# A change to a kernel

A Trainium2 kernel in raw Bass. Each change is traced through the code before it is run; then its result is given, and at the end why.

## The inputs

From the reference program:

~~~python
D_MODEL = 1024
BATCH = 1
SEQ = 1024
DEPTH = 1
HEAD_DIM = 64
A_GROUPS = ((128, 1), (512, 4), (2048, 16))
A_HEADS = 4
A_QKV_COLS = len(A_GROUPS) * 3 * A_HEADS * HEAD_DIM
A_OUT = A_HEADS * HEAD_DIM
B_Q_HEADS = 8
B_KV_HEADS = 2
B_GROUP = B_Q_HEADS // B_KV_HEADS
B_WINDOW = 128
B_Q_COLS = B_Q_HEADS * HEAD_DIM
B_KV_COLS = B_KV_HEADS * HEAD_DIM
M_HEADS = 4
M_HEAD_DIM = 128
M_Q_COLS = M_HEADS * M_HEAD_DIM
MEM_LEN = 256
IN_SPLITS = (A_QKV_COLS,
             A_QKV_COLS + B_Q_COLS,
             A_QKV_COLS + B_Q_COLS + B_KV_COLS,
             A_QKV_COLS + B_Q_COLS + 2 * B_KV_COLS)
IN_COLS = IN_SPLITS[-1] + M_Q_COLS
N_BRANCH = 3
D_FF = 2816
CONV_WIDTH = 3
ROPE_THETA = 500000.0
ROPE_DIM_FRAC = 4
BLOCK = 128
EPS = 1e-6
kernel_name = 'hybrid_dilated_swa_memory_convffn'
_drawn_inputs = setup_inputs
def setup_inputs(seed: int = 0) -> dict:
    key = jax.random.key(seed)
    ks = jax.random.split(key, 32)
    f32 = jnp.float32
    L = DEPTH
    def w(k, shape, fan_in):
        return jax.random.normal(k, shape, f32) * (fan_in ** -0.5)
    def gain(k, shape):
        return 1.0 + 0.02 * jax.random.normal(k, shape, f32)
    positions = (jax.random.randint(ks[2], (BATCH, 1), 0, 1024, dtype=jnp.int32)
                 + jnp.arange(SEQ, dtype=jnp.int32)[None, :])
    return {
        'x': jax.random.normal(ks[0], (BATCH, SEQ, D_MODEL), f32),
        'mem': jax.random.normal(ks[1], (BATCH, MEM_LEN, D_MODEL), f32),
        'positions': positions,
        'attn_norm': gain(ks[3], (L, D_MODEL)),
        'w_in': w(ks[4], (L, D_MODEL, IN_COLS), D_MODEL),
        'a_q_norm': gain(ks[5], (L, len(A_GROUPS), HEAD_DIM)),
        'a_k_norm': gain(ks[6], (L, len(A_GROUPS), HEAD_DIM)),
        'b_q_norm': gain(ks[7], (L, HEAD_DIM)),
        'b_k_norm': gain(ks[8], (L, HEAD_DIM)),
        'b_sinks': jax.random.normal(ks[9], (L, B_Q_HEADS), f32),
        'mem_norm': gain(ks[10], (L, D_MODEL)),
        'w_mem_kv': w(ks[11], (L, D_MODEL, 2 * M_Q_COLS), D_MODEL),
        'm_q_norm': gain(ks[12], (L, M_HEAD_DIM)),
        'm_k_norm': gain(ks[13], (L, M_HEAD_DIM)),
        'w_o_a': w(ks[14], (L, A_OUT, D_MODEL), A_OUT),
        'w_o_b': w(ks[15], (L, B_Q_COLS, D_MODEL), B_Q_COLS),
        'w_o_m': w(ks[16], (L, M_Q_COLS, D_MODEL), M_Q_COLS),
        'w_gate': w(ks[17], (L, D_MODEL, N_BRANCH * D_MODEL), D_MODEL),
        'b_gate': 0.01 * jax.random.normal(ks[18], (L, N_BRANCH * D_MODEL), f32),
        'w_out': w(ks[19], (L, D_MODEL, D_MODEL), D_MODEL),
        'ffn_norm': gain(ks[20], (L, D_MODEL)),
        'w_up': w(ks[21], (L, D_MODEL, 2 * D_FF), D_MODEL),
        'conv_w': w(ks[22], (L, CONV_WIDTH, 2 * D_FF), CONV_WIDTH),
        'conv_b': 0.01 * jax.random.normal(ks[23], (L, 2 * D_FF), f32),
        'w_down': w(ks[24], (L, D_FF, D_MODEL), D_FF),
    }
def setup_inputs(seed=0):
    import zlib
    import numpy as np
    out = dict(_drawn_inputs(seed))
    spreads = {}
    factors = {'attn_norm': 8.0,
     'a_q_norm': 8.0,
     'a_k_norm': 8.0,
     'b_q_norm': 8.0,
     'b_k_norm': 8.0,
     'b_sinks': 55.203,
     'mem_norm': 8.0,
     'm_q_norm': 8.0,
     'm_k_norm': 8.0,
     'b_gate': 33.767,
     'ffn_norm': 10.677,
     'conv_b': 20.917}
    for name, (base, spread) in spreads.items():
        noise = np.random.default_rng([zlib.crc32(name.encode()), seed]).standard_normal(out[name].shape)
        drawn = base * np.exp(spread * noise) if base else spread * noise
        out[name] = jnp.asarray(drawn.astype(out[name].dtype))
    for name, factor in factors.items():
        out[name] = (out[name] * factor).astype(out[name].dtype)
    return out
~~~

## The kernel

This version passes the check below. Parts that the changes do not touch are left out, as marked.

~~~python
import math
from collections import namedtuple
from contextlib import ExitStack
import concourse.bass as bass
import numpy as np
from concourse import mybir
F32 = mybir.dt.float32
F32R = mybir.dt.float32r
I32 = mybir.dt.int32
ALU = mybir.AluOpType
ACT = mybir.ActivationFunctionType
AX = mybir.AxisListType
P = 128
EPS = 1e-6
MASKED = 1e30
START_MIN = 3e38
ROPE_THETA = 500000.0
ROT = 16
HALF = ROT // 2
STAGES = [
# ... lines 21 to 29 left out
KIND = [STAGES[s][0] for s, _ in JOBS]
# ... lines 31 to 102 left out
for _j in range(NJ + LAG + 1):
    _pairs = [n for n, (j, _) in enumerate(PAIRS) if j == _j - LAG]
# ... lines 105 to 116 left out
def parts(j):
# ... lines 118 to 126 left out
    total = sum(cost[p] for p, _ in order)
    steps, run, k = [], 0, 0
    for part, slice_ in order:
        run += cost[part]
        ended = []
        while k < 8 and 8 * run >= (k + 1) * total:
            ended.append(k)
            k += 1
# ... lines 135 to 141 stand in the diff
    last = "b" if KIND[j] in B_BEHIND else "a"
    done = []
    for part, k, ended in parts(j):
        done += [8 * (JOBS[j][0] + 1) + k] if part == last else []
        if step in ended:
            return done
        if ended:
            done = []
# ... lines 150 to 153 left out
def layer(nc, x, mem, positions, attn_norm, w_in, a_q_norm, a_k_norm, b_q_norm, b_k_norm, b_sinks,
          mem_norm, w_mem_kv, m_q_norm, m_k_norm, w_o_a, w_o_b, w_o_m, w_gate, b_gate, w_out,
          ffn_norm, w_up, conv_w, conv_b, w_down, out):
    S, D = x.shape[1], x.shape[2]
# ... lines 158 to 164 left out
    with ExitStack() as whole:
        def sb(name, shape, dt=F32, ctx=whole):
            return ctx.enter_context(nc.sbuf_tensor(name, shape, dt))
        def sem(name):
            return whole.enter_context(nc.semaphore(name))
        ps = whole.enter_context(nc.psum_tensor("ps", [P, 8, 512], F32))
        act_hi = sb("act_hi", [P, NK, S], F32R)
        act_lo = sb("act_lo", [P, NK, S], F32R)
        ident = sb("ident", [P, P])
        ident_ready = sem("ident_ready")
# ... lines 175 to 191 left out
        input_projections(nc, x_t, mem_t, positions, attn_norm, w_in, a_q_norm, a_k_norm, b_q_norm,
                          b_k_norm, b_sinks, mem_norm, w_mem_kv, m_q_norm, m_k_norm, w_gate, w_raw, first_gate,
                          first_gate_in, stats_dram, factor_dram, ps, act_hi, act_lo, ident, ident_ready, half_power, attn_out,
                          mem_parts, gathered_odd)
        with ExitStack() as middle:
# ... lines 197 to 221 left out
            ffn = feed_forward(nc, sem, w_up, w_down, out_t, ps, act_hi, act_lo, attn_out, attn_lo, staging, taps, ffn_area,
                               late_slot, f_hi, f_lo, t_all, s1_odd, f_in, edge, blocks)
            gates_and_outputs(nc, x_t, w_gate, b_gate, w_o_a, w_o_b, w_o_m, w_out, ffn_norm, conv_w, conv_b, w_up, ps,
                              act_hi, act_lo, ident, half_power, attn_out, attn_hi, attn_lo, first_gate, first_gate_in,
# ... lines 226 to 238 left out
def input_projections(nc, x_t, mem_t, positions, attn_norm, w_in, a_q_norm, a_k_norm, b_q_norm, b_k_norm,
                      b_sinks, mem_norm, w_mem_kv, m_q_norm, m_k_norm, w_gate, w_raw, first_gate, first_gate_in, stats_dram, factor_dram, ps, act_hi, act_lo,
                      ident, ident_ready, half_power, attn_out, mem_parts, gathered_odd):
    NK, S = act_hi.shape[1], act_hi.shape[2]
    NX = 10
    inv_d = 1.0 / (NK * P)
    with ExitStack() as ctx:
        def sb(name, shape, dt=F32):
            return ctx.enter_context(nc.sbuf_tensor(name, shape, dt))
        def sem(name):
            return ctx.enter_context(nc.semaphore(name))
# ... lines 250 to 256 left out
        rope_cos = sb("rope_cos", [P, 3, 8, ROT])
        rope_sin = sb("rope_sin", [P, 3, 8, ROT])
# ... lines 259 to 270 left out
        prob = sb("prob", [P, 4, 2, 256])
        prob_t = sb("prob_t", [P, 2, 2, 2, P])
        square = sb("square", [P, 640])
        qk = sb("qk", [P, 2, 640])
        rope_a = sb("rope_a", [P, 10, ROT])
        rope_b = sb("rope_b", [P, 10, ROT])
        head_ss = sb("head_ss", [P, 2, 10])
        head_rstd = sb("head_rstd", [P, 2, 10])
        small = sb("small", [P, 2, 20])
        parity = sb("parity", [P, 2])
        pos_i = sb("pos_i", [P, 3, 8], I32)
# ... lines 282 to 287 stand in the diff
        x_in = [sem(f"x_in{n}") for n in range(6)]
        pos_in, const_in = sem("pos_in"), sem("const_in")
        masks_built = sem("masks_built")
# ... lines 291 to 297 stand in the diff
        proj_done, sq_done, ss_done, rstd_done, normed, roped = (
            sem(n) for n in ("proj_done", "sq_done", "ss_done", "rstd_done", "normed", "roped"))
        v_done, turned, q_done, k_done = (sem(n) for n in ("v_done", "turned", "q_done", "k_done"))
        scored, min_done, exp_done, prob_done, prob_turned, prob_copied, pv_done, o_done, sink_gap, sink_exp = (
            sem(n) for n in ("scored", "min_done", "exp_done", "prob_done", "prob_turned", "prob_copied",
                             "pv_done", "o_done", "sink_gap", "sink_exp"))
        stats_out, stats_in, shift_ready, shift_exp, factors_ready, factors_out, factor_used = (
            sem(n) for n in ("stats_out", "stats_in", "shift_ready", "shift_exp", "factors_ready",
# ... lines 306 to 310 left out
        PB, TQ, SC, PT, OB = 2, 3, 4, 6, 7
        def proj_a(j):
            return ps[:, j % 2, :]
        proj_b = ps[:, PB, 0:256]
        def x_half(n, h):
            return ps[:, (SC + h, PT + h)[n % 2] if n < 4 else TQ, :]
        scores = ps[:, SC:SC + 2, :].rearrange("p e (u n) -> p u e n", u=2)
        prob_turn = ps[:, PT, :].rearrange("p (e b n) -> p e b n", e=2, b=2)
# ... lines 319 to 335 left out
            return attn_out[:, (first - 4) // 2, 512 * (first % 2):512 * (first % 2 + pieces)]
        def x_parts(n):
            if n < 8:
                return act_hi[:, :, n * P:(n + 1) * P], act_lo[:, :, n * P:(n + 1) * P]
            return tuple(mem_parts[:, p + n - 8, :].rearrange("p (k n) -> p k n", n=P) for p in (2, 0))
        def x_split(eng, n):
            even = sum(x_low_on_pool(m) for m in range(n))
            if even:
                eng.wait_ge(x_lo_pool, even)
            eng.wait_ge(x_lo_dve, n - even)
        def x_low_on_pool(n):
            return n % 2 == 0 and n > 0
        def x_low(eng, n):
            eng.wait_ge(x_hi, n + 1)
            hi, lo = x_parts(n)
            eng.tensor_tensor(lo, x_slot[n].rearrange("p (k n) -> p k n", n=P), hi.bitcast(F32), ALU.subtract
                              ).then_inc(x_lo_pool if x_low_on_pool(n) else x_lo_dve, 1)
        def w_split(eng, n):
            on_pool, on_dve = low_count(n)
            eng.wait_ge(w_lo_pool, on_pool)
            if on_dve:
                eng.wait_ge(w_lo_dve, on_dve)
        def w_low(eng, n):
            na, nb = STAGES[n // 8][4:6]
            eng.wait_ge(w_hi_done, n + 1)
            eng.tensor_tensor(w_lo[:, n % 8, 0:na + nb], raw(n)[:, 0:na + nb],
                              w_hi[:, n % 8, 0:na + nb].bitcast(F32), ALU.subtract
                              ).then_inc(w_lo_pool if low_on_pool(n) else w_lo_dve, 1)
# ... lines 364 to 381 left out
        def count_b(n):
            return sum(KIND[j] == "B" for j, _ in PAIRS[:n])
        def count_bm(n):
            return sum(KIND[j] != "A" for j, _ in PAIRS[:n])
        def prob_of(n, u):
            return prob[:, 2 * (n % 2) + u, :, :]
# ... lines 388 to 396 left out
        def _(sp):
            def load_x(n):
                sp.dma_start(x_slot[n], x_t[n] if n < 8 else mem_t[n - 8]).then_inc(x_in[X_GROUP[n]], 16)
            def load_slice(n):
                kind, _, _, col, na, nb, _ = STAGES[n // 8]
                src = w_mem_kv if kind in ("memk", "memv") else w_in
                k = n % 8
                if raw_before(n) is not None:
# ... lines 405 to 418 stand in the diff
                                     (384, b_q_norm[0]), (448, b_k_norm[0]), (512, m_q_norm[0]), (640, m_k_norm[0])):
                        sp.dma_start(gains[:, off:off + src.shape[0]], src.partition_broadcast(P)).then_inc(const_in, 16)
                    sp.dma_start(neg_sink[:, :], b_sinks[0].partition_broadcast(P)).then_inc(const_in, 16)
# ... lines 422 to 434 stand in the diff
            load_constants()
            for n in range(4, 8):
                load_x(n)
            def reorder_stats():
                sp.wait_ge(exp_done, 2 * pairs_before(last_job_of[3] + 1))
                sp.dma_start(stats_dram[0].rearrange("(t p) c -> p t c", p=P), stats[:, 0]).then_inc(stats_out, 16)
                for b in range(2):
                    sp.dma_start(stats_dram[1].rearrange("(b i r) c -> b i r c", b=2, r=4)[b],
# ... lines 443 to 458 left out
            for n in range(8, 8 * len(STAGES)):
# ... lines 460 to 473 left out
                load_slice(n)
            for q in (4, 5):
                load_factors(q)
            w_split(sp, 8 * len(STAGES) - 1)
            sp.dma_start(first_gate, w_gate[0].rearrange("(k p) n -> p k n", p=P)[:, :, 0:P]).then_inc(first_gate_in, 16)
        @block.gpsimd
        def _(pool):
            chain = [0]
            def link(ins):
# ... lines 483 to 501 stand in the diff
                link(pool.tensor_scalar(row_rstd[:, n:n + 1], row_sums[:, n:n + 1], inv_d, EPS, ALU.mult, ALU.add))
                pool.tensor_tensor(row_rstd[:, n:n + 1], row_rstd[:, n:n + 1], half_power[:, 0:1],
                                   ALU.pow).then_inc(x_rstd, 1)
            def norm_and_rope(j):
                s, t = JOBS[j]
                kind, order, g = STAGES[s][:3]
                if kind not in QK_KINDS:
# ... lines 509 to 512 left out
                link(pool.tensor_scalar(head_rstd[:, i % 2, 0:nh], head_ss[:, i % 2, 0:nh], 1.0 / dh, EPS,
                                        ALU.mult, ALU.add))
# ... lines 515 to 522 left out
                for h0, h1, off in parts:
                    ins = pool.tensor_tensor(buf[:, h0:h1, :], buf[:, h0:h1, :],
                                             gains[:, off:off + dh].unsqueeze(1).to_broadcast([P, h1 - h0, dh]), ALU.mult)
# ... lines 526 to 530 left out
                if kind == "A" and g == 0 and t == 0:
                    pool.wait_ge(rope_ready, 1)
                cos = rope_cos[:, order, t, :].unsqueeze(1).to_broadcast([P, nh, ROT])
                sin = rope_sin[:, order, t, :].unsqueeze(1)
                link(pool.tensor_tensor(rope_a[:, 0:nh, :], buf[:, :, 0:ROT], cos, ALU.mult))
                link(pool.tensor_tensor(rope_b[:, 0:nh, 0:HALF], buf[:, :, HALF:ROT],
                                        sin[:, :, 0:HALF].to_broadcast([P, nh, HALF]), ALU.mult))
                link(pool.tensor_tensor(rope_b[:, 0:nh, HALF:ROT], buf[:, :, 0:HALF],
                                        sin[:, :, HALF:ROT].to_broadcast([P, nh, HALF]), ALU.mult))
                pool.tensor_tensor(buf[:, :, 0:ROT], rope_a[:, 0:nh, :], rope_b[:, 0:nh, :],
                                   ALU.add).then_inc(roped, 1)
            def gather_low(j):
                gather_from(pool, j)
# ... lines 544 to 552 stand in the diff
            for j in range(NJ + LAG + 1):
                if 0 <= j - 1 < NJ:
                    norm_and_rope(j - 1)
                if 4 <= j + 3 < NX:
                    x_rms(j + 3)
                if j == 1:
                    x_low(pool, 2)
                if 4 <= j + 2 < NX and j % 2 == 0:
                    x_low(pool, j + 2)
                if strided(j + 1):
                    gather_low(j + 1)
        @block.scalar
        def _(act):
            def x_high(n):
                act.wait_ge(x_gained, 2 * n + 2)
                if n == 8:
                    x_split(act, 4)
                act.activation(x_parts(n)[0], x_slot[n].rearrange("p (k n) -> p k n", n=P), ACT.Copy).then_inc(x_hi, 1)
            chain = [0]
            def link(ins):
                chain[0] += 1
                ins.then_inc(act_chain, 1)
                act.wait_ge(act_chain, chain[0])
            def x_square(n):
                act.wait_ge(x_in[X_GROUP[n]], 16 * X_GROUP.count(X_GROUP[n]))
# ... lines 578 to 586 stand in the diff
                if n >= 8:
                    act.wait_ge(w_used, n - 7)
                act.activation(w_hi[:, n % 8, 0:na + nb], raw(n)[:, 0:na + nb], ACT.Copy).then_inc(w_hi_done, 1)
            def squares(j):
                kind = KIND[j]
                act.wait_ge(proj_done, j + 1)
                if kind in QK_KINDS:
                    i = count(QK_KINDS, j)
# ... lines 595 to 614 left out
            def copy_q(j):
# ... lines 616 to 623 left out
                scale = -(1.0 / math.sqrt(128 if kind == "M" else 64))
                act.activation(q_ring[:, j % RQ, 0:nb, :], ps[:, TQ, :].rearrange("p (b n) -> p b n", n=P)[:, 0:nb, :],
                               ACT.Copy, scale=scale).then_inc(q_done, 1)
            def exps(n):
# ... lines 628 to 630 left out
                for u in range(2):
# ... lines 632 to 634 left out
                    for e in range(2):
                        low, total = unit_stats(n, u, e)
                        src = scores[:, u, e, :] if kind == "M" else prob_of(n, u)[:, e, c0:256]
                        ins = act.activation(prob_of(n, u)[:, e, c0:256], src, ACT.Exp, bias=low, scale=-1.0, accum_out=total)
                        if e == 0:
                            link(ins)
                    ins.then_inc(exp_done, 1)
                if kind == "B":
                    act.wait_ge(sink_gap, count_b(n) + 1)
                    act.activation(small[:, n % 2, 8:12], small[:, n % 2, 8:12], ACT.Exp).then_inc(sink_exp, 1)
            def copy_probs(n, u):
                c0 = 0 if has_prev(PAIRS[n][0]) else 1
                act.wait_ge(prob_turned, 2 * n + u + 1)
# ... lines 648 to 661 stand in the diff
            x_square(3)
            for j in range(NJ + LAG + 1):
                if 0 <= j - 1 < NJ:
                    squares(j - 1)
                for n in released(j - 1, 7):
                    cast_slice(n)
# ... lines 668 to 674 stand in the diff
                    if k in step_slices(j):
                        n = steps_before(j) + step_slices(j).index(k)
                        at(copy_probs, n - 1, 0)
                        at(exps, n)
                    if k in second_turns(j):
                        at(copy_probs, steps_before(j) + second_turns(j)[k] - 1, 1)
                    if j == 1 and k in (1, 5):
                        x_high(2 if k == 1 else 3)
# ... lines 683 to 692 left out
        def _(dve):
            chain = [0]
            def link(ins):
                chain[0] += 1
                ins.then_inc(dve_chain, 1)
                dve.wait_ge(dve_chain, chain[0])
            def x_scale(n):
                dve.wait_ge(x_rstd, n + 1)
                dve.tensor_scalar(x_slot[n], x_slot[n], row_rstd[:, n:n + 1], None, ALU.mult).then_inc(x_scaled, 1)
            def x_gain(n, h):
                dve.wait_ge(x_turned, 2 * n + h + 1)
                if n == 0:
                    dve.wait_ge(gain_ready, 1)
# ... lines 706 to 753 stand in the diff
                    return
                i = count(QK_KINDS, j)
                nh, dh = {"memk": (4, 128), "A": (8, 64), "B": (10, 64), "M": (4, 128)}[kind]
                dve.wait_ge(sq_done, i + 1)
                if i >= 2:
                    dve.wait_ge(rstd_done, i - 1)
                dve.tensor_reduce(head_ss[:, i % 2, 0:nh], square[:, 0:nh * dh].rearrange("p (h d) -> p h d", d=dh),
                                  AX.X, ALU.add).then_inc(ss_done, 1)
            def normalise(j):
# ... lines 763 to 774 left out
                if kind == "B":
                    dve.wait_ge(v_done, count(V_KINDS, j + 1))
                    link(dve.tensor_tensor(buf[:, 0:ha, :].rearrange("p (u e) d -> p e u d", e=2),
                                           proj_a(j).rearrange("p (e u d) -> p e u d", e=2, d=dh),
                                           head_rstd[:, i % 2, 0:ha].rearrange("p (e u) -> p e u", e=2).unsqueeze(3)
                                           .to_broadcast([P, 2, 4, dh]), ALU.mult))
                else:
                    ins = dve.tensor_tensor(buf[:, 0:ha, :], proj_a(j).rearrange("p (h d) -> p h d", d=dh), rstd[:, 0:ha, :], ALU.mult)
                if kind == "B":
                    ins = dve.tensor_tensor(buf[:, ha:nh, :], proj_b[:, 0:P].rearrange("p (h d) -> p h d", d=dh),
                                            rstd[:, ha:nh, :], ALU.mult)
# ... lines 786 to 788 left out
            def copy_k(j):
# ... lines 790 to 795 left out
                bank = ps[:, TQ, :].rearrange("p (b n) -> p b n", n=P)
# ... lines 797 to 805 left out
            def minima(n):
# ... lines 807 to 812 left out
                if kind == "M":
                    dve.tensor_reduce(small[:, n % 2, 0:4].rearrange("p (u e) -> p u e", u=2), scores, AX.X, ALU.min
# ... lines 815 to 819 left out
                for u in range(2):
                    for e in range(2):
                        low, _ = unit_stats(n, u, e)
# ... lines 823 to 836 left out
            def divide(n):
# ... lines 838 to 847 left out
                for u in range(2):
                    for e in range(2):
                        i = 16 + 2 * u + e
                        ins = dve.tensor_scalar(prob_of(n, u)[:, e, c0:256], prob_of(n, u)[:, e, c0:256],
                                                small[:, n % 2, i:i + 1], None, ALU.mult)
# ... lines 853 to 855 left out
            def copy_out(n):
# ... lines 857 to 860 left out
                dve.tensor_copy(attn_out[:, rows[0]:rows[1], t * P:(t + 1) * P],
                                ps[:, OB, 0:P * (rows[1] - rows[0])].rearrange("p (u n) -> p u n", n=P)).then_inc(o_done, 1)
            def merge_factors():
# ... lines 864 to 879 left out
                for g in range(3):
                    link(dve.tensor_tensor(f[:, g], e[:, g], sums[g], ALU.mult))
# ... lines 882 to 884 left out
                for g in range(3):
                    ins = dve.tensor_tensor(f[:, g], e[:, g], total, ALU.mult)
# ... lines 887 to 889 left out
            def merge_use(m):
# ... lines 891 to 894 left out
                if g == 0:
                    dve.tensor_tensor(dst, rows, dst, ALU.mult).then_inc(factor_used, 1)
                    dve.wait_ge(factor_used, m + 1)
                    return
                src = attn_out[:, 2 * g + pair, :]
                if g == 1:
                    src = src.rearrange("p (r b i) -> p b i r", r=4, b=2)[:, half]
                    rows, dst = (a.rearrange("p (i r) -> p i r", r=4) for a in (rows, dst))
                else:
                    src = src.rearrange("p (t i) -> p i t", t=8)[:, half * 64:(half + 1) * 64]
                    rows, dst = (a.rearrange("p (i t) -> p i t", t=8) for a in (rows, dst))
                dve.tensor_tensor(src, rows, src, ALU.mult).then_inc(factor_used, 1)
# ... lines 907 to 937 stand in the diff
                    x_gain(j + 2, 0)
                if 0 <= j - 1 < NJ and 0 not in step_slices(j):
                    normalise(j - 1)
                for k in range(8):
                    if k in step_slices(j):
                        n = steps_before(j) + step_slices(j).index(k)
                        at(minima, n)
                        at(copy_out, n - 2)
# ... lines 946 to 948 left out
                        kind = KIND[j - LAG] if j - LAG < NJ else None
                        if kind in ("B", "M") and k == step + DIVIDE_BEHIND[kind]:
                            at(divide, steps_before(j) + step_slices(j).index(step))
                    if k == 0 and 0 in step_slices(j) and 0 <= j - 1 < NJ:
                        normalise(j - 1)
                    if k == 3 and j == 1:
                        for h in range(2):
# ... lines 956 to 963 stand in the diff
                        x_scale(j + 3)
                    if 0 <= j - 1 < NJ and k == turn_at(j - 1)[KIND[j - 1] == "B"]:
                        copy_k(j - 1)
                    for n in released(j, k) if k < 7 else []:
                        w_low(dve, n)
                if j == merge_from:
                    merge_factors()
# ... lines 971 to 976 stand in the diff
                pe.wait_ge(x_scaled, n + 1)
                if n == 1:
                    pe.wait_ge(gain_ready, 1)
                elif n in (2, 3):
                    pe.wait_ge(x_gained, 2 * n - 4 + h + 1)
                elif n >= 4 and h == 0:
                    bank_free(n - 3, 0)
                elif n >= 4:
                    pe.wait_ge(x_gained, 2 * n + 1)
                for k in range(4):
                    ins = pe.transpose(x_half(n, h)[:, k * P:(k + 1) * P], x_slot[n][:, (4 * h + k) * P:(4 * h + k + 1) * P],
                                       ident[:])
# ... lines 989 to 994 stand in the diff
                n = 8 * s + k
                if part == "a" and k == 0:
                    if kind in ("memk", "memv"):
                        x_split(pe, NX - 1 + t)
                    elif s == 0:
                        x_split(pe, t + 1)
                    if strided(j):
# ... lines 1002 to 1033 left out
            def turn(j, batch):
# ... lines 1035 to 1042 left out
                bank = ps[:, TQ, :].rearrange("p (b n) -> p b n", n=P)
                buf = qk[:, i % 2, :]
                if kind == "B" and batch == 1:
                    ins = pe.transpose(bank[:, 0, :], buf[:, 512:640], ident[:])
                else:
                    for b in range(4):
                        ins = pe.transpose(bank[:, b, :], buf[:, b * P:(b + 1) * P], ident[:])
# ... lines 1050 to 1078 left out
            def turn_probs(n, u):
# ... lines 1080 to 1086 left out
                for e in range(2):
                    for b in range(0 if has_prev(j) else 1, 2):
                        ins = pe.transpose(prob_turn[:, e, b, :], prob_of(n, u)[:, e, b * P:(b + 1) * P], ident[:])
                ins.then_inc(prob_turned, 1)
            def weigh_values(n):
# ... lines 1092 to 1099 left out
                for u in range(2):
                    for e in range(2):
                        for b in range(first, 2):
                            if kind == "M":
                                h = 2 * u + e
                                value = v_mem[:, b, h * P:(h + 1) * P]
                                dst = ps[:, OB, h * P:(h + 1) * P]
                            else:
                                c = 64 * (2 * u + e if kind == "A" else e)
                                value = v_ring[:, (j - 1 + b) % RK, c:c + 64]
                                dst = ps[64 * e:64 * e + 64, OB, u * P:(u + 1) * P]
# ... lines 1111 to 1180 left out
def gates_and_outputs(nc, x_t, w_gate, b_gate, w_o_a, w_o_b, w_o_m, w_out, ffn_norm, conv_w, conv_b, w_up, ps,
                      act_hi, act_lo, ident, half_power, attn_out, attn_hi, attn_lo, first_gate, first_gate_in,
# ... lines 1183 to 1189 left out
    HALF = [slice(0, 512), slice(512, 1024)]
    with ExitStack() as ctx:
        def sem(name):
            return ctx.enter_context(nc.semaphore(name))
# ... lines 1194 to 1210 left out
        def turned(t):
            return ps[:, 4 + 2 * (t % 2):6 + 2 * (t % 2), :].rearrange("p b n -> p (b n)")
# ... lines 1213 to 1242 left out
        def gate_bank(p, i):
            return ps[:, gate_product(p, i) % 8, :]
# ... lines 1245 to 1260 left out
        def _(sp):
# ... lines 1262 to 1299 left out
            with nc.allow_non_contiguous_dma(reason="one bias or gain per partition"):
# ... lines 1301 to 1361 left out
        def _(act):
# ... lines 1363 to 1500 left out
            act.activation(taps[:].rearrange("p j n -> p (j n)"), ps[:, 0, 0:4 * TAPS], ACT.Copy).then_inc(edge.taps_ready, 1)
            ffn.scalar(act)
        @block.gpsimd
        def _(pool):
# ... lines 1505 to 1559 left out
            for t in range(NT):
# ... lines 1561 to 1565 left out
                pool.tensor_scalar(rstd[:, t:t + 1], sums[:, t:t + 1], 1.0 / D, EPS, ALU.mult, ALU.add).then_inc(x1_rs, 1)
# ... lines 1567 to 1576 left out
        def _(dve):
# ... lines 1578 to 1689 left out
            def weigh(f, b, half):
# ... lines 1691 to 1697 left out
                dve.tensor_tensor(dst, ps[:, 4 + at % 4, :], gate[:, GATE_AT[b], HALF[half]], ALU.mult).then_inc(weighed, 1)
# ... lines 1699 to 1711 left out
            def gained(t):
# ... lines 1713 to 1715 left out
                dve.tensor_tensor(ffn.transposed(t), turned(t).rearrange("p (k n) -> p k n", n=P),
                                  gain.unsqueeze(2).to_broadcast([P, NK, P]), ALU.mult).then_inc(x1_gained, 1)
# ... lines 1718 to 1720 left out
            for n, (t, half) in enumerate(SUMS):
# ... lines 1722 to 1725 left out
                dve.tensor_tensor(dst, ps[:, n % 4, :], dst, ALU.add).then_inc(x1_done, 1)
# ... lines 1727 to 1733 left out
                dve.tensor_scalar(staged[:, t % 2, :], x1[:, t, :], rstd[:, t:t + 1], None, ALU.mult).then_inc(x1_scaled, 1)
# ... lines 1735 to 1737 left out
        def _(pe):
# ... lines 1739 to 1787 left out
            for f in range(NK):
                for b in range(BR):
# ... lines 1790 to 1794 left out
                    for half in range(2):
# ... lines 1796 to 1800 left out
                        for i in range(tiles):
                            for m, (w, a) in enumerate(((o_hi, attn_hi), (o_hi, attn_lo), (o_lo, attn_hi))):
                                ins = pe.matmul(ps[:, 4 + at % 4, :], w[:, i0 + i, :], a[:, t0 + i, HALF[half]],
                                                start=(i == 0 and m == 0), stop=(i == tiles - 1 and m == 2))
                        ins.then_inc(out_summed, 1)
            def turn(t):
# ... lines 1807 to 1809 left out
                for k in range(NK):
                    ins = pe.transpose(turned(t)[:, k * P:(k + 1) * P], staged[:, t % 2, k * P:(k + 1) * P], ident[:])
                ins.then_inc(x1_turned, 1)
            def share(n, k):
                t, half = SUMS[n]
                slot = WO_SLOT[half * NK + k]
                for i, (a, w) in enumerate(((act_hi, 0), (act_hi, 1), (act_lo, 0))):
                    ins = pe.matmul(ps[:, n % 4, :], a[:, k, t * P:(t + 1) * P], wo[:, slot, w, :],
# ... lines 1818 to 1838 left out
            for j in range(4):
                ins = pe.transpose(ps[:, 0, j * TAPS:(j + 1) * TAPS], taps_raw[:, j, :], ident[0:TAPS, 0:TAPS])
# ... lines 1841 to 1847 left out
def feed_forward(nc, sem, w_up, w_down, out_t, ps, act_hi, act_lo, attn_out, attn_lo, staging, taps, ffn_area, late_slot,
                 f_hi, f_lo, t_all, s1_odd, f_in, edge, blocks):
    NK, S, NT = act_hi.shape[1], act_hi.shape[2], 8
    FT = w_down.shape[1] // P
    H = S // 2
    HALF = [slice(0, H), slice(H, S)]
# ... lines 1854 to 1900 left out
    def bank(p, i):
        return ps[:, bank_of(p, i), :]
# ... lines 1903 to 1912 left out
        if part in PARTS:
# ... lines 1914 to 2060 left out
    def t_sums(dve, t):
        x2, x1 = transposed(t), transposed(t - 4)
        own = attn_out[:, t, :].rearrange("p (k n) -> p k n", n=P)
# ... lines 2064 to 2067 left out
        dve.tensor_tensor(own[:, 4:NK], x2[:, 4:NK], x2[:, 0:4], ALU.subtract).then_inc(edge.t_made, 1)
        dve.tensor_tensor(own[:, 0:4], x2[:, 0:4], x1[:, 0:4], ALU.subtract).then_inc(edge.t_made, 1)
        dve.wait_ge(edge.t_made, at + 2)
        dve.tensor_tensor(x1[:, 0:4], own[:, 4:NK], x1[:, 0:4], ALU.add).then_inc(edge.t_made, 1)
# ... lines 2072 to 2078 left out
    def scalar(act):
# ... lines 2080 to 2103 left out
        def own_tap(p, e):
# ... lines 2105 to 2118 left out
            act.activation(conv[:, e, :], u(p)[:, e, :], ACT.Identity, scale=taps[:, 2, feature:feature + 1],
# ... lines 2120 to 2219 left out
    def vector(dve):
        def other_taps(p, e):
# ... lines 2222 to 2224 left out
            dve.scalar_tensor_tensor(out=dst[:, 1:S], in0=src[:, 0:S - 1], scalar=taps[:, 1, feature:feature + 1],
                                     in1=dst[:, 1:S], op0=ALU.mult, op1=ALU.add).then_inc(tapped, 1)
            dve.wait_ge(tapped, at + 1)
            dve.scalar_tensor_tensor(out=dst[:, 2:S], in0=src[:, 0:S - 2], scalar=taps[:, 0, feature:feature + 1],
                                     in1=dst[:, 2:S], op0=ALU.mult, op1=ALU.add).then_inc(tapped, 1)
        def product(p):
            dve.wait_ge(silu_done, p + 1)
            dve.wait_ge(tapped, 4 * p + 2)
            dve.tensor_tensor(conv[:, 0, :], conv[:, 0, :], conv[:, 1, :], ALU.mult).then_inc(z_done, 1)
# ... lines 2234 to 2266 left out
        def add(h, i):
# ... lines 2268 to 2272 left out
            dve.tensor_tensor(dst, ps[:, BANK[i], :], dst, ALU.add).then_inc(y_added, 1)
# ... lines 2274 to 2342 left out
    def tensor(pe):
# ... lines 2344 to 2371 left out
        def share(h, k, i):
# ... lines 2373 to 2376 left out
            for n, (a, b) in enumerate(((0, 0), (0, 1), (1, 0))):
                ins = pe.matmul(ps[:, BANK[i], :], z[a], w[b][:, HALF[half]],
# ... lines 2379 to 2403 left out
_INS = ['x', 'mem', 'positions', 'attn_norm', 'w_in', 'a_q_norm', 'a_k_norm', 'b_q_norm', 'b_k_norm', 'b_sinks',
# ... lines 2405 to 2424 left out
~~~

## The check

Each version is built for the chip and then run in the instruction-level simulator with its race detector on. The run must end, and the outputs must be finite and agree with the reference within bounds. A version can fail by a data race, a semaphore race, a deadlock, NaN or inf, wrong values, a read of memory that it has not written, or a refusal by the build. The simulator fills memory that was never written with NaN and refuses most reads of bytes that still belong to an earlier tile. The race detector takes semaphore waits and drains, with what follows from them, as order. Queue order serves between TensorE's matmuls and transposes, except in the row-tile case below; on another engine it does not order a compute instruction's write after an earlier compute instruction's read, whatever the distance. It also counts as data races, when nothing orders them, two engines on one PSUM bank and 32-partition quadrant, reads included; two matmuls from different row tiles of one tiling mode into one bank and quadrant; and two Pool instructions in which different Q7 cores both read or both write the same 16 partitions, the cores being counted from each operand's start partition. A wait on an engine's compute instruction covers its earlier compute instructions. Most reads of SBUF or PSUM bytes last written under another tensor's name are refused, padding included.

## Change 1, to the kernel above

~~~diff
--- before.py
+++ after.py
@@ -135,7 +135,7 @@
         steps.append((part, slice_, ended))
     return steps
 def low_on_pool(n):
-    return n in (0, 2, 4, 6, 7)
+    return n in (0, 2, 4, 6)
 def released(j, step):
     if not 0 <= j < NJ or not is_last(j) or j == NJ - 1:
         return []
@@ -282,6 +282,8 @@
         pos_f = sb("pos_f", [P, 3, 8])
         freq = sb("freq", [P, HALF])
         angle = prob[:, 1, :, :].rearrange("p a b -> p (a b)")[:, 0:384].rearrange("p (s n) -> p s n", s=2)
+        pos_rows, row_pos = prob[0:8, 3, 0, 0:P].bitcast(I32), prob[0:8, 3, 1, 0:P]
+        own_signs = prob[:, 2, 1, 0:64]
         turns = prob_t[:, 0, :, :, :].rearrange("p e b n -> p (e b n)")[:, 0:384].rearrange("p (s n) -> p s n", s=2)
         merge = {n: sb(f"merge_{n}", [P, w]) for n, w in
                  (("max", 32), ("e", 96), ("total", 32), ("f", 96))}
@@ -291,7 +293,7 @@
         gain_in, gain_turned, gain_ready = sem("gain_in"), sem("gain_turned"), sem("gain_ready")
         x_sq, x_rstd, x_scaled, x_turned, x_gained, x_hi, x_lo_pool, x_lo_dve = (
             sem(n) for n in ("x_sq", "x_rstd", "x_scaled", "x_turned", "x_gained", "x_hi", "x_lo_pool", "x_lo_dve"))
-        angles_ready, sines_ready, rope_ready = sem("angles_ready"), sem("sines_ready"), sem("rope_ready")
+        pos_cast, pos_turned, angles_ready, rope_ready = sem("pos_cast"), sem("pos_turned"), sem("angles_ready"), sem("rope_ready")
         sink_ready = sem("sink_ready")
         raw_in = [sem(f"raw_in{n}") for n in range(10)]
         w_hi_done, w_lo_pool, w_lo_dve, w_used = (sem(n) for n in ("w_hi_done", "w_lo_pool", "w_lo_dve", "w_used"))
@@ -405,14 +407,6 @@
                     w_split(sp, raw_before(n))
                 sp.dma_start(raw(n)[:, 0:na + nb],
                              src[0, k * P:(k + 1) * P, col:col + na + nb]).then_inc(raw_in[raw_group(n)], 16)
-            def load_positions():
-                with nc.allow_non_contiguous_dma(reason="positions, once"):
-                    p0 = positions[0]
-                    sp.dma_start(pos_i[:, 0, :], p0.rearrange("(t p) -> p t", p=P)).then_inc(pos_in, 16)
-                    for b in range(2):
-                        sp.dma_start(pos_i[:, 1, :].rearrange("p (r b) -> p b r", b=2)[:, b],
-                                      p0.rearrange("(b i r) -> b i r", b=2, r=4)[b]).then_inc(pos_in, 16)
-                    sp.dma_start(pos_i[:, 2, :], p0.rearrange("(i t) -> i t", t=8)).then_inc(pos_in, 16)
             def load_constants():
                 with nc.allow_non_contiguous_dma(reason="gains, once"):
                     for off, src in ((0, a_q_norm[0].rearrange("g d -> (g d)")), (192, a_k_norm[0].rearrange("g d -> (g d)")),
@@ -422,13 +416,10 @@
             load_x(0)
             sp.dma_start(gain_rows[0:NK, :], attn_norm[0].rearrange("(k p) -> k p", p=P)).then_inc(gain_in, 16)
             sp.dma_start(gain_rows[NK:2 * NK, :], mem_norm[0].rearrange("(k p) -> k p", p=P)).then_inc(gain_in, 16)
-            for n in range(4):
+            for n in range(2):
                 load_slice(n)
             load_x(1)
-            for n in range(4, 6):
-                load_slice(n)
-            load_positions()
-            for n in range(6, 8):
+            for n in range(2, 8):
                 load_slice(n)
             for n in (2, 3):
                 load_x(n)
@@ -483,19 +474,19 @@
                 chain[0] += 1
                 ins.then_inc(pool_chain, 1)
                 pool.wait_ge(pool_chain, chain[0])
-            link(pool.memset(ident[:], 0.0))
-            pool.affine_select(out=ident[:], in_=ident[:], compare_op=ALU.not_equal, fill=1.0, base=0,
-                               pattern=[[-1, P]], channel_multiplier=1).then_inc(ident_ready, 1)
             link(pool.memset(half_power[:], -0.5))
             freqs = np.exp(np.arange(HALF, dtype=np.float32) * np.float32(-2.0 * math.log(ROPE_THETA) / ROT))
             for f in range(HALF):
                 link(pool.memset(freq[:, f:f + 1], float(freqs[f])))
+            link(pool.memset(ident[:], 0.0))
+            pool.affine_select(out=ident[:], in_=ident[:], compare_op=ALU.not_equal, fill=1.0, base=0,
+                               pattern=[[-1, P]], channel_multiplier=1).then_inc(ident_ready, 1)
             link(pool.memset(masks[:], 0.0))
             for m, sign, base in ((0, 1, -1), (1, 1, 0), (2, -1, 0), (3, -1, 0)):
                 link(pool.affine_select(out=masks[:, m, :], in_=masks[:, m, :], compare_op=ALU.is_ge, fill=MASKED,
                                         base=base, pattern=[[sign, P]], channel_multiplier=-sign))
-            link(pool.memset(prob[:, 1, 1, 0:64], 0.0))
-            pool.affine_select(out=prob[:, 1, 1, 0:64], in_=prob[:, 1, 1, 0:64], compare_op=ALU.not_equal, fill=MASKED,
+            link(pool.memset(own_signs, 0.0))
+            pool.affine_select(out=own_signs, in_=own_signs, compare_op=ALU.not_equal, fill=MASKED,
                                base=0, pattern=[[-2, 64]], channel_multiplier=1).then_inc(masks_built, 1)
             def x_rms(n):
                 pool.wait_ge(x_sq, n + 1)
@@ -544,9 +535,8 @@
                 pool.tensor_copy(gathered(j)[:, 1], columns(act_lo, j)).then_inc(lo_gathered, 1)
             x_rms(0)
             w_low(pool, 0)
-            w_low(pool, 2)
             x_rms(1)
-            for k in (4, 6, 7):
+            for k in (2, 4, 6):
                 w_low(pool, k)
             x_rms(2)
             x_rms(3)
@@ -578,9 +568,16 @@
                 if n >= 1:
                     act.wait_ge(x_sq, n)
                 act.activation(squares_junk[:], x_slot[n], ACT.Square, accum_out=row_sums[:, n:n + 1]).then_inc(x_sq, 1)
-            def sines():
+            def rope_tables():
                 act.wait_ge(angles_ready, 1)
-                act.activation(turns[:, :, :], angle[:, :, :], ACT.Sin).then_inc(sines_ready, 1)
+                cos_v = angle[:, 0, :].rearrange("p (o f) -> p o f", f=HALF)
+                sin_v = angle[:, 1, :].rearrange("p (o f) -> p o f", f=HALF)
+                rc = rope_cos[:].rearrange("p o t f -> p (o t) f")
+                rs = rope_sin[:].rearrange("p o t f -> p (o t) f")
+                act.activation(rc[:, :, 0:HALF], cos_v, ACT.Sin)
+                act.activation(rc[:, :, HALF:ROT], cos_v, ACT.Sin)
+                act.activation(rs[:, :, 0:HALF], sin_v, ACT.Sin, scale=-1.0)
+                act.activation(rs[:, :, HALF:ROT], sin_v, ACT.Sin).then_inc(rope_ready, 1)
             def cast_slice(n):
                 _, _, _, col, na, nb, _ = STAGES[n // 8]
                 act.wait_ge(raw_in[raw_group(n)], 16 * raw_uses(n))
@@ -648,14 +645,22 @@
                 if n >= 1:
                     act.wait_ge(pv_done, n)
                 act.activation(prob_t[:, u, :, c0:2, :], prob_turn[:, :, c0:2, :], ACT.Copy).then_inc(prob_copied, 1)
+            def load_positions():
+                with nc.allow_non_contiguous_dma(reason="positions, once"):
+                    p0 = positions[0]
+                    act.dma_start(pos_rows, p0.rearrange("(t p) -> t p", p=P)).then_inc(pos_in, 16)
+                    act.dma_start(pos_i[:, 1, :].rearrange("p (b r) -> p b r", b=2),
+                                  p0.rearrange("(b i r) -> i b r", b=2, r=4)).then_inc(pos_in, 16)
+                    act.dma_start(pos_i[:, 2, :], p0.rearrange("(i t) -> i t", t=8)).then_inc(pos_in, 16)
+            load_positions()
             act.wait_ge(gain_turned, 1)
             act.activation(norm_gain[:].rearrange("p a k -> p (a k)"), ps[:, OB, 0:2 * NK], ACT.Copy).then_inc(gain_ready, 1)
             x_square(0)
-            for k in range(4):
+            for k in range(2):
                 cast_slice(k)
+            x_square(1)
             x_high(0)
-            x_square(1)
-            for k in range(4, 8):
+            for k in range(2, 8):
                 cast_slice(k)
             x_high(1)
             x_square(2)
@@ -668,7 +673,7 @@
                 if 4 <= j + 3 < NX:
                     x_square(j + 3)
                 if j == 1:
-                    sines()
+                    rope_tables()
                 if strided(j + 1):
                     gather_high(j + 1)
                 for k in range(8):
@@ -706,48 +711,42 @@
                 g = norm_gain[:, n // 8, 4 * h:4 * h + 4].unsqueeze(2).to_broadcast([P, 4, P])
                 dve.tensor_tensor(x_slot[n][:, 512 * h:512 * h + 512].rearrange("p (k n) -> p k n", n=P),
                                   x_half(n, h).rearrange("p (k n) -> p k n", n=P), g, ALU.mult).then_inc(x_gained, 1)
-            def angles():
-                dve.wait_ge(pos_in, 16 * 4)
+            def own_masks():
                 dve.wait_ge(masks_built, 1)
-                link(dve.tensor_reduce(parity[:, 1:2], prob[:, 1, 1, 0:64], AX.X, ALU.add))
+                link(dve.tensor_reduce(parity[:, 1:2], own_signs, AX.X, ALU.add))
                 link(dve.tensor_scalar(parity[:, 0:1], parity[:, 1:2], -1.0, MASKED, ALU.mult, ALU.add))
                 own = masks[:, 3, :].rearrange("p (i h) -> p h i", h=2)
                 for h in range(2):
-                    ins = dve.tensor_scalar(own[:, h, :], own[:, h, :], parity[:, h:h + 1], None, ALU.max)
-                    if h == 0:
-                        link(ins)
-                link(ins)
-                link(dve.tensor_copy(pos_f[:], pos_i[:]))
+                    link(dve.tensor_scalar(own[:, h, :], own[:, h, :], parity[:, h:h + 1], None, ALU.max))
+            def cast_positions():
+                dve.wait_ge(pos_in, 16 * 3)
+                dve.tensor_copy(row_pos, pos_rows).then_inc(pos_cast, 1)
+                link(dve.tensor_copy(pos_f[:, 1, :].rearrange("p (r b) -> p b r", b=2), pos_i[:, 1, :].rearrange("p (b r) -> p b r", b=2)))
+                link(dve.tensor_copy(pos_f[:, 2, :], pos_i[:, 2, :]))
+                dve.wait_ge(pos_turned, 1)
+                link(dve.tensor_copy(pos_f[:, 0, :], ps[:, PB, 0:8]))
+            def angles():
+                dve.wait_ge(ident_ready, 1)
                 for part in range(2):
                     link(dve.tensor_tensor(angle[:, part, :].rearrange("p (o f) -> p o f", f=HALF),
                                            pos_f[:].rearrange("p o t -> p (o t)").unsqueeze(2).to_broadcast([P, 24, HALF]),
                                            freq[:].unsqueeze(1).to_broadcast([P, 24, HALF]), ALU.mult))
-            def reduce_angles():
-                magic = 1.5 * 2.0 ** 23
-                two_pi = 2.0 * math.pi
-                part1 = 6.28125
-                part2 = 507.0 / 262144.0
-                part3 = two_pi - part1 - part2
+            magic = 1.5 * 2.0 ** 23
+            two_pi = 2.0 * math.pi
+            part1 = 6.28125
+            part2 = 507.0 / 262144.0
+            part3 = two_pi - part1 - part2
+            def whole_turns():
                 link(dve.tensor_scalar(turns[:, 0, :], angle[:, 0, :], 1.0 / two_pi, 0.25, ALU.mult, ALU.add))
                 link(dve.tensor_scalar(turns[:, 0, :], turns[:, 0, :], magic, None, ALU.add))
                 link(dve.tensor_scalar(turns[:, 1, :], angle[:, 1, :], 1.0 / two_pi, magic, ALU.mult, ALU.add))
                 link(dve.tensor_scalar(turns[:, :, :], turns[:, :, :], -magic, None, ALU.add))
-                for part in (part1, part2, part3):
-                    link(dve.scalar_tensor_tensor(out=angle[:, :, :], in0=turns[:, :, :], scalar=-part, in1=angle[:, :, :],
-                                                  op0=ALU.mult, op1=ALU.add))
+            def less_turns(part):
+                link(dve.scalar_tensor_tensor(out=angle[:, :, :], in0=turns[:, :, :], scalar=-part, in1=angle[:, :, :],
+                                              op0=ALU.mult, op1=ALU.add))
+            def bounded_angles():
                 link(dve.tensor_scalar(angle[:, 0, :], angle[:, 0, :], math.pi / 2, None, ALU.add))
                 dve.tensor_scalar(angle[:, :, :], angle[:, :, :], 3.1415925, -3.1415925, ALU.min, ALU.max).then_inc(angles_ready, 1)
-            def rope_tables():
-                dve.wait_ge(sines_ready, 1)
-                cos_v = turns[:, 0, :].rearrange("p (o f) -> p o f", f=HALF)
-                sin_v = turns[:, 1, :].rearrange("p (o f) -> p o f", f=HALF)
-                rc = rope_cos[:].rearrange("p o t f -> p (o t) f")
-                rs = rope_sin[:].rearrange("p o t f -> p (o t) f")
-                link(dve.tensor_copy(rc[:, :, 0:HALF], cos_v))
-                link(dve.tensor_copy(rc[:, :, HALF:ROT], cos_v))
-                link(dve.tensor_scalar(rs[:, :, 0:HALF], sin_v, -1.0, None, ALU.mult))
-                dve.tensor_copy(rs[:, :, HALF:ROT], sin_v).then_inc(rope_ready, 1)
-                dve.wait_ge(rope_ready, 1)
             def sum_squares(j):
                 kind = KIND[j]
                 if kind not in QK_KINDS:
@@ -907,31 +906,38 @@
                 dve.wait_ge(factor_used, m + 1)
                 dve.tensor_tensor(dst, dst, src, ALU.add).then_inc(group_added, 1)
                 dve.wait_ge(group_added, 4 * pair + 2 * (g - 1) + half + 1)
+            cast_positions()
+            angles()
+            whole_turns()
+            less_turns(part1)
+            less_turns(part2)
             x_scale(0)
-            w_low(dve, 1)
             for h in range(2):
                 x_gain(0, h)
+            w_low(dve, 1)
             x_low(dve, 0)
+            x_scale(1)
             w_low(dve, 3)
-            x_scale(1)
+            less_turns(part3)
+            bounded_angles()
             w_low(dve, 5)
             for h in range(2):
                 x_gain(1, h)
+            w_low(dve, 7)
             x_low(dve, 1)
             x_scale(2)
-            angles()
-            reduce_angles()
+            x_scale(3)
             for j in range(NJ + LAG + 1):
                 if 0 <= j - 1 < NJ:
                     sum_squares(j - 1)
                 for n in released(j - 1, 7):
                     w_low(dve, n)
                 if j == 1:
-                    x_scale(3)
                     for h in range(2):
                         x_gain(2, h)
-                    rope_tables()
+                    own_masks()
                 if j == 2:
+                    dve.wait_ge(rope_ready, 1)
                     dve.wait_ge(const_in, 16 * 7)
                     link(dve.tensor_scalar(neg_sink[:, :], neg_sink[:, :], -1.0, None, ALU.mult))
                 if 4 <= j + 2 < NX:
@@ -956,8 +962,8 @@
                             x_gain(3, h)
                     if k == 3 and 4 <= j + 2 < NX:
                         x_gain(j + 2, 1)
-                    if k == 5 and j == 1:
-                        x_low(dve, 3)
+                    if k in (2, 5) and j == 1:
+                        x_low(dve, 2 if k == 2 else 3)
                     if k == 5 and 4 <= j + 2 < NX and j % 2 == 1:
                         x_low(dve, j + 2)
                     if k == 6 and 4 <= j + 3 < NX:
@@ -971,6 +977,8 @@
         @block.tensor
         def _(pe):
             pe.wait_ge(ident_ready, 1)
+            pe.wait_ge(pos_cast, 1)
+            pe.transpose(ps[:, PB, 0:8], row_pos, ident[0:8, 0:8]).then_inc(pos_turned, 1)
             pe.wait_ge(gain_in, 32)
             pe.transpose(ps[:, OB, 0:2 * NK], gain_rows, ident[0:2 * NK, 0:2 * NK]).then_inc(gain_turned, 1)
             def turn_x(n, h):
@@ -989,6 +997,8 @@
                 ins.then_inc(x_turned, 1)
             for h in range(2):
                 turn_x(0, h)
+            for _ in range(14):
+                pe.transpose(ps[:, TQ, 0:P], ident[:], ident[:])
             def project(j, part, k):
                 s, t = JOBS[j]
                 kind, order, _, _, na, nb, tiles = STAGES[s]
~~~

### Trace

1. The diff, hunk by hunk:
 - `low_on_pool` drops 7.
 - `pos_rows`, `row_pos` and `own_signs` are new views in `prob`.
 - Semaphores `pos_cast` and `pos_turned` are added and `sines_ready` goes.
 - Position loads leave SP, and the SP order of slices and x tiles changes.
 - Pool builds `half_power` and `freq` before `ident`, and `own_signs` moves to `prob[:, 2, 1, 0:64]`.
 - Pool's opening order becomes w_low 0, then 2, 4, 6.
 - ACT gets `rope_tables`, writing the tables directly from `angle`.
 - ACT issues the position DMAs, and `x_square(1)` precedes `x_high(0)`.
 - DVE's angle work is split into pieces and moved to the front, and `own_masks` goes to j == 1.
 - DVE waits on `rope_ready` at j == 2.
 - DVE's `x_low` at j == 1 becomes k in (2, 5), for n = 2 and 3.
 - PE transposes `row_pos` into bank PB, and writes 14 idle transposes to bank TQ.

2. Slice lows. Pool issues 0, 2, 4, 6 and DVE issues 1, 3, 5, 7, which matches the new `low_on_pool`. Both run in ascending order, each incrementing its own semaphore. The body of `low_count` is left out, so its dependence on `low_on_pool` is not visible; the printed counts are consistent with the new set.

3. Positions. The three ACT DMAs give 48, and DVE waits for `16 * 3`. `pos_rows` is [8, 128] in `prob` block 3, row 0. The cast writes row 1 of block 3, so source and destination are disjoint. `pos_i[:, 1]` holds (b r) order, and the cast writes it through `"p (r b) -> p b r"`, giving the old (r b) order. `pos_i[:, 0, :]` is unwritten now; only slots 1 and 2 are cast, so it is never read. Slot 0 of `pos_f` comes from `ps[:, PB, 0:8]`, the [8, 128] to [128, 8] transpose.

4. Can this start-up hang? DVE waits for `pos_turned`. PE needs `ident_ready` (Pool, which waits for nobody there) and `pos_cast`, which DVE raises before its wait. ACT issues the loads before any wait. No cycle appears.

5. Is bank PB overwritten while DVE reads it? PE goes on to `turn_x(0, h)`, which waits `x_scaled >= 1`. DVE raises that in `x_scale(0)`, after the linked copy out of PB. Every projection comes later in PE's queue, so the read is ordered.

6. `freq` on DVE: `angles` waits `ident_ready`. Pool now writes `freq` with linked memsets before `ident`, so that wait covers them. The 14 transposes write TQ from `ident` alone. No printed reader of TQ exists at this point, and later TQ writes come from PE in queue order.

7. Rope tables. ACT waits `angles_ready`, raised by `bounded_angles` before the DVE loop. The four activations write disjoint columns and share only reads. Inputs are clamped to ±3.1415925, and `scale=-1.0` keeps that range, so the tables equal the old ones. Pool waits `rope_ready`. DVE waits it at j == 2 before later probability writes; the value of LAG is left out, so first use of `prob` blocks 0 and 1 at j >= 2 is not shown directly.

8. `own_signs` occupies block 2, row 1, columns 0 to 63. `angle` covers block 1 and the position views cover block 3, so there is no overlap. `own_masks` waits `masks_built`, and its four operations are linked.

9. Opening x pipeline. DVE: `x_scale(0)` needs `x_rstd` 1, from Pool after ACT's first square. `x_low(0)` needs `x_hi` 1, and ACT's `x_high(0)` follows `x_square(1)`, which needs only the x1 load and `x_sq` 1. `x_scale(1)` needs `x_rstd` 2; Pool reaches it after w_low 0. `x_low(1)` needs `x_hi` 2, after cast 7. `x_scale(3)` needs `x_sq` 4, which ACT's `x_square(3)` gives before its loop. No cycle is visible.

10. The x lows at j == 1. DVE now runs `x_low(dve, 2 if k == 2 else 3)`. Was block 2 taken away from Pool? Pool's loop is outside every hunk and still reads `if j == 1:` / `x_low(pool, 2)`. `x_low_on_pool` also stays `n % 2 == 0 and n > 0`, which is true for 2. So block 2 is subtracted twice, once on each engine.

11. Both calls write `x_parts(2)[1]`, which is `act_lo[:, :, 256:384]` on 128 partitions. Each call's own wait is `eng.wait_ge(x_hi, 3)`, met by ACT's `x_high(2)` at k = 1 of j = 1. Does anything order one write after the other?
 - Pool before its call: `norm_and_rope(0)` (its waits are on norm work for job 0, `const_in` and `rope_ready`) and `x_rms(4)`, waiting `x_sq` 5 from ACT. ACT raises that before its k loop.
 - DVE before k = 2: `sum_squares(0)`, `x_gain(2, h)`, `own_masks`, `normalise(0)`. These involve earlier Pool work at most, such as `rstd_done`, not Pool's `x_low`.
 - DVE's `x_scale(4)` at k == 6 comes after its write, and it waits for `x_rstd`, which precedes Pool's `x_low(2)`.
 No printed line makes either engine wait for the other's `x_lo_pool` before writing. The engines have separate instruction streams, so this is an unordered write against write.

12. Semaphore effect. Both calls select `x_lo_pool`, so block 2 gives two increments. `x_split(pe, 3)` wants `x_lo_pool` 1, met by whichever engine finishes first, while the other may still write bytes PE reads. `x_split(pe, 5)` wants 2 for blocks 2 and 4, but block 2 alone supplies 2. `x_lo_dve` gets 0, 1, 3 as before, so those waits still pass and nothing hangs.

13. Values: both subtractions give the same bytes for block 2 if `x_slot[2]` is intact, so the first trouble is ordering rather than numbers.

14. Weighing. The double subtraction of block 2 is certain on every schedule. Its two overlapping writes occur at j = 1 of the Pool and DVE loops, and PE's first wait on `x_lo_pool` for block 2 at j = 2 of its own. The ambiguous count on that semaphore comes second, as a possible semaphore race. The forecast is a data race on `act_lo` between Pool and DVE.

Verdict before the run: it fails with a data race (chance of passing: 4 in 100).

### Result

The version failed with a data race.

~~~text
RaceCondition: Single-core race (core 0)
WRITE(act_lo) without proper synchronization with prior op WRITE(act_lo) which is DVE instruction #38, but this WRITE is only synchronized with DVE instructions through #37.
Prior Instruction I-2354 : DVE TensorTensor wait:S[x_hi]>=3 out=[dt.float32r@act_lo_set+256:[[8192, 128], [1024, 8], [1, 128]]] in=[dt.float32@attn_out_set+4096:[[10240, 128], [1, 1024]], dt.float32@act_hi_set+256:[[8192, 128], [1024, 8], [1, 128]]] op=AluOpType.subtract  update:S[x_lo_pool]++1
Current Instruction I-351 :  PL TensorTensor wait:S[x_hi]>=3 out=[dt.float32r@act_lo_set+256:[[8192, 128], [1024, 8], [1, 128]]] in=[dt.float32@attn_out_set+4096:[[10240, 128], [1, 1024]], dt.float32@act_hi_set+256:[[8192, 128], [1024, 8], [1, 128]]] op=AluOpType.subtract  update:S[x_lo_pool]++1
~~~

## Trying a fix

Steps 10 to 12 found it: DVE's I-2354 and Pool's I-351 are the two `x_low` calls for block 2, both waiting `x_hi` 3. A repair needs one writer and a matching count; DVE stays, as the change intends, so Pool's call and `x_low_on_pool(2)` go.

~~~diff
--- before.py
+++ after.py
@@ -347,5 +347,5 @@
             eng.wait_ge(x_lo_dve, n - even)
         def x_low_on_pool(n):
-            return n % 2 == 0 and n > 0
+            return n % 2 == 0 and n > 2
         def x_low(eng, n):
             eng.wait_ge(x_hi, n + 1)
@@ -546,6 +546,4 @@
                 if 4 <= j + 3 < NX:
                     x_rms(j + 3)
-                if j == 1:
-                    x_low(pool, 2)
                 if 4 <= j + 2 < NX and j % 2 == 0:
                     x_low(pool, j + 2)
~~~

DVE alone writes blocks 0 to 3, 5, 7 and 9 in order, and Pool writes 4, 6 and 8, so every `x_split` count matches its blocks. DVE's wait for `x_hi` 3 follows its own `x_gain(2, h)`, so no new cycle appears. The risk is a left-out wait with a fixed count, an ordering that Pool's removed wait supplied, or a fault in the moved position work or in `prob` reuse that this race hid. Chance of passing: 80 in 100.

The patched version passed the check.

The pass confirms that one writer and a matching predicate suffice in the simulator; the patched version was not run on a chip. This cures the fault without an added wait, and the risks that the forecast named did not show. It keeps DVE's call at `k == 2` and gives up Pool's share in block 2's low part. The two hunks were tested together, so neither is proven alone. No further place needs mending.

## Why change 1 failed

The deciding rule is that two engines may write the same bytes only where semaphore waits or drains, or what follows from them, order one write after the other. The message applies it, and the Trainium skill's architecture overview says that engines run in parallel and synchronize only through semaphores. Before the change Pool was block 2's sole writer.

Both writes carry the same values while `x_slot[2]` and the high part are intact, so the reported overlap alone may do no damage on a chip. The surplus `x_lo_pool` increment could, however, release SP before block 4 is written. Whether timing allows that is not settled by the printed code, and it was not run.

The trace in hindsight. The forecast before the first run was right. Steps 10 and 11 decided it, and the counts of step 12 hold. The surplus increment is gone in the patched version, where `x_split(pe, 5)` asks for `x_lo_pool` 1, from block 4, and `x_lo_dve` 4, from blocks 0 to 3. Steps 2 and 7 rested on left-out lines (`low_count`, `LAG`). The pass settles, for the simulator, the doubts about the positions, the tables written by ACT and the early use of `prob`.

To carry over. When a change moves a tile's work from one engine to another, look for the old call in the unchanged loops, and recount the predicate that chooses the semaphore, here `x_low_on_pool`, together with every wait computed from it.
